# A change to a kernel

A Trainium2 kernel in Tile for eight cores. Each change is traced through the code before it is run; then its result is given, and at the end why.

## The inputs

From the reference program:

~~~python
D_MODEL = 1024
BATCH = 1
SEQ = 512
DEPTH = 2
N_MIXERS = 2
N_NSA_LAYERS = (DEPTH + N_MIXERS - 1) // N_MIXERS
N_DIFF_LAYERS = DEPTH // N_MIXERS
REL_BUCKETS = 32
REL_MAX_DIST = 128
N_BIAS_MAPS = 16
NSA_HEADS = 16
NSA_GROUPS = 4
NSA_HPG = NSA_HEADS // NSA_GROUPS
NSA_HEAD_DIM = D_MODEL // NSA_HEADS
NSA_WIDTH = NSA_HEADS * NSA_HEAD_DIM
NSA_KV = NSA_GROUPS * NSA_HEAD_DIM
CMP_BLOCK = 32
CMP_STRIDE = 16
CMP_HIDDEN = 2 * NSA_HEAD_DIM
SEL_BLOCK = 64
SEL_TOPK = 8
WINDOW = 512
NSA_QBLOCK = 64
NSA_SPLIT_SIZES = [NSA_WIDTH] + [NSA_KV] * 6 + [3 * NSA_HEADS, NSA_WIDTH]
NSA_IN = sum(NSA_SPLIT_SIZES)
DIFF_HEADS = 8
DIFF_HALF = D_MODEL // (2 * DIFF_HEADS)
DIFF_VDIM = 2 * DIFF_HALF
DIFF_WIDTH = DIFF_HEADS * DIFF_VDIM
DIFF_IN = 4 * DIFF_WIDTH
DIFF_QBLOCK = 128
NEG = -1e30
BIG = 1e9
EPS = 1e-6
kernel_name = "hybrid_nsa_diffattn_sandwich"
_drawn_inputs = setup_float32
def setup_float32(seed: int = 0) -> dict:
    key = jax.random.key(0)
    ks = jax.random.split(key, 20)
    nrm = jax.random.normal
    f32 = jnp.float32
    A, Bn = N_NSA_LAYERS, N_DIFF_LAYERS
    ld = CMP_BLOCK * NSA_HEAD_DIM
    return {
        "x": nrm(ks[0], (BATCH, SEQ, D_MODEL), f32),
        "rel_bias_table": 0.3 * nrm(ks[1], (REL_BUCKETS, N_BIAS_MAPS), f32),
        "norm_pre": 1.0 + 0.05 * nrm(ks[2], (DEPTH, D_MODEL), f32),
        "norm_post": 1.0 + 0.05 * nrm(ks[3], (DEPTH, D_MODEL), f32),
        "nsa_w_in": nrm(ks[4], (A, D_MODEL, NSA_IN), f32) * D_MODEL ** -0.5,
        "nsa_cmp_pe_k": 0.5 * nrm(ks[5], (A, CMP_BLOCK, NSA_HEAD_DIM), f32),
        "nsa_cmp_w1_k": nrm(ks[6], (A, ld, CMP_HIDDEN), f32) * ld ** -0.5,
        "nsa_cmp_w2_k": nrm(ks[7], (A, CMP_HIDDEN, NSA_HEAD_DIM), f32) * CMP_HIDDEN ** -0.5,
        "nsa_cmp_pe_v": 0.5 * nrm(ks[8], (A, CMP_BLOCK, NSA_HEAD_DIM), f32),
        "nsa_cmp_w1_v": nrm(ks[9], (A, ld, CMP_HIDDEN), f32) * ld ** -0.5,
        "nsa_cmp_w2_v": nrm(ks[10], (A, CMP_HIDDEN, NSA_HEAD_DIM), f32) * CMP_HIDDEN ** -0.5,
        "nsa_w_out": nrm(ks[11], (A, NSA_WIDTH, D_MODEL), f32) * NSA_WIDTH ** -0.5,
        "diff_w_in": nrm(ks[12], (Bn, D_MODEL, DIFF_IN), f32) * D_MODEL ** -0.5,
        "diff_lambda_q1": 0.1 * nrm(ks[13], (Bn, DIFF_HALF), f32),
        "diff_lambda_k1": 0.1 * nrm(ks[14], (Bn, DIFF_HALF), f32),
        "diff_lambda_q2": 0.1 * nrm(ks[15], (Bn, DIFF_HALF), f32),
        "diff_lambda_k2": 0.1 * nrm(ks[16], (Bn, DIFF_HALF), f32),
        "diff_subln": 1.0 + 0.05 * nrm(ks[17], (Bn, DIFF_WIDTH), f32),
        "diff_w_out": nrm(ks[18], (Bn, DIFF_WIDTH, D_MODEL), f32) * DIFF_WIDTH ** -0.5,
    }
def setup_float32(seed=0):
    import zlib
    import numpy as np
    out = dict(_drawn_inputs(seed))
    spreads = {}
    factors = {'diff_lambda_k1': 2.86, 'diff_lambda_k2': 3.076}
    for name, (base, spread) in spreads.items():
        noise = np.random.default_rng([zlib.crc32(name.encode()), seed]).standard_normal(out[name].shape)
        drawn = base * np.exp(spread * noise) if base else spread * noise
        out[name] = __import__('jax').numpy.asarray(drawn.astype(out[name].dtype))
    for name, factor in factors.items():
        out[name] = (out[name] * factor).astype(out[name].dtype)
    return out
def setup_inputs():
    return {k: jnp.asarray(v).astype(jnp.bfloat16) for k, v in setup_float32(0).items()}
~~~

## The kernel

This version passes the check below. Lines that stand in the diff are not repeated here, as marked.

~~~python
import math
import numpy as np
import ml_dtypes
from concourse import mybir
import concourse.bass as bass
BF = mybir.dt.bfloat16
F32 = mybir.dt.float32
AF = mybir.ActivationFunctionType
OP = mybir.AluOpType
AX = mybir.AxisListType
RG = [list(range(8))]
MESH = ("core_a", "core_b", "hbm")
EPS = 1e-6
NEG = -1e30
LAMBDA_INIT = 0.8 - 0.6 * math.exp(-0.3)
NJ = 1040
J0 = 32
WX = 872
XNEAR = 225
def input_shard_spec():
    return {"rel_bias_table": (None, MESH)}
def _rel_bucket(n):
    n = np.maximum(n, 0)
    nf = np.maximum(n, 1).astype(np.float32)
    large = 16 + (np.log(nf / np.float32(16)) / np.float32(math.log(8.0)) * np.float32(16)).astype(np.int32)
    return np.where(n < 16, n, np.minimum(large, 31))
def _consts():
    dist = 512 - np.arange(NJ)
    onehot = np.zeros((33, NJ), np.float32)
    for j, d in enumerate(dist):
        onehot[32 if d < 0 else int(_rel_bucket(np.array(d))), j] = 1.0
    rev = np.zeros((128, 2, 128), np.float32)
    for p in range(128):
        for hh in range(2):
            rev[p, hh, 127 - (hh * 64 + p % 64)] = 1.0
    ident = np.eye(128, dtype=np.float32)
    m = np.arange(128)
    quad = (m[:, None] % 32 == m[None, :] % 32).astype(np.float32)
    blk = np.zeros((128, 4), np.float32)
    for p in range(128):
        if p % 32 != 31:
            blk[p, p // 32] = 1.0
    anyc = np.ones((128, 1), np.float32)
    anyc[:31, 0] = 0.0
    onehot[31, :] -= 1.0
    f = np.concatenate([quad, blk, anyc], axis=1)
    b = np.concatenate([rev.reshape(128, 256), ident], axis=1).astype(ml_dtypes.bfloat16)
    return onehot.astype(ml_dtypes.bfloat16), b, f
def kernel(tc, ins, outs):
    nc = tc.nc
    V, A, G, PE = nc.vector, nc.scalar, nc.gpsimd, nc.tensor
    onehot_np, cb_np, cf_np = _consts()
    onehot_d = nc.inline_tensor(onehot_np, name="c_onehot")
    cb_d = nc.inline_tensor(cb_np, name="c_bf")
    cf_d = nc.inline_tensor(cf_np, name="c_f32")
    rv_d = nc.dram_tensor("rv_scratch", [2, NJ], BF)
    x = ins["x"][0]
    w_in = ins["nsa_w_in"][0].rearrange("(k p) c -> p k c", p=128)
    dw_in = ins["diff_w_in"][0].rearrange("(k p) c -> p k c", p=128)
    with tc.sbuf_pool(name="sb", bufs=1) as sb, \
         tc.psum_pool(name="p_s", bufs=4) as p_s, \
         tc.psum_pool(name="p_m", bufs=2) as p_m, \
         tc.psum_pool(name="p_o", bufs=2) as p_o, \
         tc.manual_schedule(engines={mybir.EngineType.PE}):
        def T(shape, dt, name):
            return sb.tile(shape, dt, name=name)
        def MM(shape, name, dt=F32):
            return p_m.tile(shape, dt, name=name, tag="mm")
        def SS(shape, name, dt=F32):
            return p_s.tile(shape, dt, name=name, tag="ss")
        def OO(shape, name):
            return p_o.tile(shape, F32, name=name, tag="oo")
        warm = T([128, 512], BF, "warm")
        V.memset(warm[:], 0.0)
        ones = T([128, 128], BF, "ones")
        V.memset(ones[:], 1.0)
        mhalf = T([128, 4], F32, "mhalf")
# ... lines 78 to 87 stand in the diff
        V.memset(Pc[:], 0.0)
        gp8 = T([8, 128], BF, "gp8")
        oneh = T([33, NJ], BF, "oneh")
        cb = T([128, 384], BF, "cb")
        cf = T([128, 133], F32, "cf")
        xn = T([128, 4, 1024], BF, "xn")
        W1 = T([128, 8, 646], BF, "W1")
        A.dma_start(out=tab[0:32, :], in_=ins["rel_bias_table"][:, :])
        A.dma_start(out=oneh[:], in_=onehot_d[:, :])
        A.dma_start(out=gp8[:], in_=ins["norm_pre"][0].rearrange("(k p) -> k p", p=128))
        nc.sync.dma_start(out=cb[:], in_=cb_d[:, :])
        for t in range(4):
            nc.sync.dma_start(out=xn[:, t, :], in_=x[128 * t:128 * t + 128, :])
        pid = nc.partition_id()
        grp = pid // 2
        w_kv = w_in[:, :, 1024:2560].rearrange("p k (s c) -> p k s c", s=6)
        def load_kv(dst, first, step):
            for i in range(2):
# ... lines 106 to 158 stand in the diff
        pb = [MM([128, 512], "pb0"), MM([128, 512], "pb1"), OO([128, 512], "pb2")]
        heat(4, pb[0], 512)
        rv = T([2, NJ], BF, "rv")
        WT = T([128, 2, WX], BF, "WT")
        for i, (a, b) in enumerate(((0, 512), (512, 1024), (1024, NJ))):
            PE.matmul(pb[i][0:2, 0:b - a], lhsT=tab[:, :], rhs=oneh[:, a:b], start=True, stop=True, skip_group_check=True)
            if i == 1:
                A.activation(rv[:, a:b], pb[i][0:2, 0:b - a], AF.Copy)
            else:
                V.tensor_copy(rv[:, a:b], pb[i][0:2, 0:b - a])
        G.dma_start(out=rv_d[:, :], in_=rv[:])
        def rsqrt_mean(src, width, name, n=1):
            v = T([128, n], F32, name + "_v")
            r = T([128, n], F32, name + "_r")
            V.tensor_scalar(v[:], src, 1.0 / width, EPS, op0=OP.mult, op1=OP.add)
            G.tensor_tensor(r[:], v[:], mhalf[:, 0:n], op=OP.pow)
            return r
        pgp = p_o.tile([128, 8], BF, name="pgp", tag="oo")
        PE.transpose(pgp[:], gp8[:], ident[0:8, 0:8])
        gpf = T([128, 8], F32, "gpf")
        V.tensor_copy(gpf[:], pgp[:])
        xg = T([128, 8, 512], BF, "xg")
        xj = T([128, 1024], BF, "xj")
        sx = T([128, 4], F32, "sx")
        rn = T([128, 4], F32, "rn")
        rh = T([128, 4], F32, "rh")
        rq = T([128, 4], F32, "rq")
        rhi = T([128, 4], BF, "rhi")
        rlo = T([128, 4], F32, "rlo")
        dg = T([128, 2, 4, 128], BF, "dg")
        for v in range(2):
            tx = [SS([128, 4, 256], "tx", BF) for i in range(2)]
            for tt in range(2):
                t = 2 * v + tt
# ... lines 193 to 214 stand in the diff
        kvc = T([128, 544], BF, "kvc")
        rb = T([128, 512], F32, "rb")
        def proj1(p_, c0, v):
            for k in range(8):
                PE.matmul(p_[:, 256 * v:256 * v + 256], lhsT=W1[:, k, c0:c0 + 128], rhs=xg[:, k, 256 * v:256 * v + 256],
                          start=(k == 0), stop=(k == 7), skip_group_check=True)
        pq_ = MM([128, 512], "pq")
        heat(2, pq_, 512)
        proj1(pq_, 0, 0)
        proj1(pq_, 0, 1)
        pk_ = MM([128, 512], "pk")
        proj1(pk_, 256, 0)
        prb = OO([128, 512], "prb")
        for v in range(2):
            c = slice(256 * v, 256 * v + 256)
            for i in range(2):
                PE.matmul(prb[:, c], lhsT=ones[:], rhs=dg[:, i, 2 * v:2 * v + 2].rearrange("p a b -> p (a b)"),
                          start=(i == 0), stop=(i == 1), skip_group_check=True)
            A.activation(rb[:, c], prb[:, c], AF.Copy)
        proj1(pk_, 256, 1)
        V.scalar_tensor_tensor(qT[:], pq_[:], 0.125, rb[:], op0=OP.mult, op1=OP.mult)
        V.tensor_tensor(KA[:], pk_[:], rb[:], op=OP.mult)
# ... lines 237 to 279 stand in the diff
        def natural1(t):
            p_ = MM([128, 262], "pnat")
# ... lines 282 to 375 stand in the diff
                PE.transpose(pt[:, i, :], src[:, 2 * hv + i, :], ident)
            oT = T([128, 8, 32], BF, name + "_oT")
            V.tensor_copy(oT[:].rearrange("p s f -> p (s f)"), pt[:].rearrange("p a b -> p (a b)"))
            oA = T([128, 8, 32], BF, name + "_oA")
            with tc.collective(replica_groups=RG, shared_outs=[oA[:]], sems=1, stream=name) as cc:
                (recv,) = cc.sems
                inc = cc.remote_dma_broadcast_einops(oA[:], oT[:], remote_sem=recv, rearrange="R p S f -> S p R f")
                cc.wait_inc(recv, inc, acquire=[oA[:]])
            return oA
        def allgather(dst, src, pat, name):
            with tc.collective(replica_groups=RG, shared_outs=[dst[:]], sems=1, stream=name) as cc:
# ... lines 387 to 428 stand in the diff
            u2T = T([128, 8, 32], BF, "u2T%d" % hv)
            V.tensor_copy(u2T[:].rearrange("p (q j) t -> p j q t", q=4), pt[:].rearrange("p j (q t) -> p j q t", q=4))
            U[hv] = T([128, 8, 8, 32], BF, "U%d" % hv)
            allgather(U[hv], u2T, "R p k f -> S p k R f", "ag%d" % hv)
        q2 = T([128, 512], BF, "q2")
        k2 = T([128, 512], BF, "k2")
        tz2 = T([128, 4, 128], F32, "tz2")
        z2 = T([128, 4, 128], F32, "z2")
        subh = T([128, 128], F32, "subh")
        def proj2(hv, i):
            u, dst = U[hv], (q2, k2)[i]
            p_ = MM([128, 256], "pproj2")
            for k in range(8):
                PE.matmul(p_[:], lhsT=D1[:, k, i, :], rhs=u[:, k, :, :].rearrange("p a b -> p (a b)"), start=(k == 0), stop=(k == 7))
            A.activation(dst[:, 256 * hv:256 * hv + 256], p_[:], AF.Copy, scale=0.125 if i == 0 else 1.0)
        def natural2(t):
            u, tt = U[t // 2], t % 2
            p_ = MM([128, 256], "pnat2")
# ... lines 447 to 554 stand in the diff
~~~

## The check

Each version is built for the chip and then run in the instruction-level simulator with its race detector on. The run must end, and the outputs must be finite and agree with the reference within bounds. A version can fail by a data race, a semaphore race, a deadlock, NaN or inf, wrong values, a read of memory that it has not written, or a refusal by the build. The simulator fills memory that was never written with NaN and refuses most reads of bytes that still belong to an earlier tile. Tile gives a tile its slot at its first write; tiles of one tag take their slots in the order in which the code first writes them, while other ready work may be reordered; a deadlock over slots is found when the kernel is built.

## Change 1, to the kernel above

~~~diff
--- before.py
+++ after.py
@@ -78,10 +78,8 @@
         V.memset(mhalf[:], -0.5)
         tab = T([33, 2], BF, "tab")
         V.memset(tab[32:33, :], NEG)
-        Vn = T([128, 4, 2, 65], BF, "Vn")
-        V.memset(Vn[:, :, :, 64:65], 1.0)
-        V2 = T([128, 4, 129], BF, "V2")
-        V.memset(V2[:, :, 128:129], 1.0)
+        Vn = T([128, 4, 128], BF, "Vn")
+        V2 = T([128, 4, 128], BF, "V2")
         hs = T([128, 2, 32], F32, "hs")
         V.memset(hs[:], 0.0)
         Pc = T([128, 2, 4, 32], BF, "Pc")
@@ -106,53 +104,15 @@
                 nc.sync.dma_start(out=W1[:, :, dst + 64 * i:dst + 64 * i + 64], in_=w_kv[:, :, first + i * step, bass.ds(grp * 64, 64)])
         nc.sync.dma_start(out=W1[:, :, 0:128], in_=w_in[:, :, bass.ds(pid * 128, 128)])
         load_kv(256, 2, 2)
-        load_kv(128, 0, 1)
         load_kv(384, 3, 2)
         nc.sync.dma_start(out=W1[:, :, 512:640], in_=w_in[:, :, bass.ds(pid * 128 + 2608, 128)])
         nc.sync.dma_start(out=W1[:, :, 640:646], in_=w_in[:, :, bass.ds(pid * 6 + 2560, 6)])
+        load_kv(128, 0, 1)
         rev = cb[:, 0:256].rearrange("p (a b) -> p a b", a=2)
         ident = cb[:, 256:384]
         quad = cf[:, 0:128]
         blk = cf[:, 128:132]
         anyc = cf[:, 132:133]
-        C1 = T([128, 32, 128], BF, "C1")
-        for i, s in enumerate("kv"):
-            nc.sync.dma_start(out=C1[64 * i:64 * i + 64, :, :],
-                              in_=ins["nsa_cmp_w1_" + s][0].rearrange("(j d) h -> d j h", d=64))
-        nc.sync.dma_start(out=cf[:], in_=cf_d[:, :])
-        pe = T([32, 128], BF, "pe")
-        W2k = T([128, 2, 64], BF, "W2k")
-        W2v = T([128, 64], BF, "W2v")
-        for i, s in enumerate("kv"):
-            nc.sync.dma_start(out=pe[:, 64 * i:64 * i + 64], in_=ins["nsa_cmp_pe_" + s][0])
-        for i in range(2):
-            nc.sync.dma_start(out=W2k[:, i, :], in_=ins["nsa_cmp_w2_k"][0])
-        nc.sync.dma_start(out=W2v[:], in_=ins["nsa_cmp_w2_v"][0])
-        WO = T([128, 8, 1024], BF, "WO")
-        wo_r = ins["nsa_w_out"][0].rearrange("(k p) c -> p k c", p=128)
-        for i in range(4):
-            nc.sync.dma_start(out=WO[:, 2 * i:2 * i + 2, :], in_=wo_r[:, 2 * i:2 * i + 2, :])
-        xres = T([128, 2, 256], BF, "xres")
-        gpost = T([128, 2, 256], BF, "gpost")
-        gpre2 = T([128, 256], BF, "gpre2")
-        for q in range(4):
-            sl = slice(32 * q, 32 * q + 32)
-            cs = slice(256 * q, 256 * q + 256)
-            nc.sync.dma_start(out=xres[sl, :, :], in_=x.rearrange("(v t) c -> t v c", v=2)[bass.ds(pid * 32, 32), :, cs])
-            nc.sync.dma_start(out=gpost[sl, :, :], in_=ins["norm_post"][:, cs].unsqueeze(0).to_broadcast([32, 2, 256]))
-            nc.sync.dma_start(out=gpre2[sl, :], in_=ins["norm_pre"][1, cs].unsqueeze(0).to_broadcast([32, 256]))
-        D1 = T([128, 8, 4, 128], BF, "D1")
-        def load_d1(i):
-            nc.sync.dma_start(out=D1[:, :, i, :], in_=dw_in[:, :, bass.ds(pid * 128 + 1024 * i, 128)])
-        load_d1(0)
-        load_d1(1)
-        lamv = T([128, 4, 64], BF, "lamv")
-        for i, n in enumerate(("q1", "k1", "q2", "k2")):
-            nc.sync.dma_start(out=lamv[:, i, :], in_=ins["diff_lambda_" + n][0:1, :].to_broadcast([128, 64]))
-        sub = T([128, 128], BF, "sub")
-        nc.sync.dma_start(out=sub[:], in_=ins["diff_subln"][0:1, bass.ds(pid * 128, 128)].to_broadcast([128, 128]))
-        WO2 = T([128, 8, 1024], BF, "WO2")
-        wo2_r = ins["diff_w_out"][0].rearrange("(k p) c -> p k c", p=128)
         def heat(n, tile, width):
             for _ in range(n):
                 PE.matmul(tile[:, 0:width], lhsT=warm[:, 0:128], rhs=warm[:, 0:width], start=True, stop=True, skip_group_check=True)
@@ -193,22 +153,65 @@
                 A.activation(xj[:], xn[:, t, :], AF.Square, accum_out=sx[:, t:t + 1])
                 for k in range(8):
                     PE.transpose(tx[k // 4][:, k % 4, 128 * tt:128 * tt + 128], xn[:, t, 128 * k:128 * k + 128], ident)
-            for k in range(8):
-                V.tensor_scalar(xg[:, k, 256 * v:256 * v + 256], tx[k // 4][:, k % 4, :], gpf[:, k:k + 1], None, op0=OP.mult)
             c = slice(2 * v, 2 * v + 2)
             r_ = rsqrt_mean(sx[:, c], 1024, "rn%d" % v, 2)
-            V.tensor_copy(rn[:, c], r_[:])
+            for k in range(8):
+                if v == 1 and k in (2, 5, 7):
+                    A.activation(xg[:, k, 256 * v:256 * v + 256], tx[k // 4][:, k % 4, :], AF.Copy, scale=gpf[:, k:k + 1])
+                else:
+                    V.tensor_scalar(xg[:, k, 256 * v:256 * v + 256], tx[k // 4][:, k % 4, :], gpf[:, k:k + 1], None, op0=OP.mult)
+            if v == 0:
+                for h in range(2):
+                    base = rv_d[h:h + 1, J0:J0 + 1]
+                    src = bass.AP(tensor=base.tensor, offset=base.offset, ap=[[1, 64], [64, 2], [1, WX]])
+                    G.dma_start(out=WT[64 * h:64 * h + 64, :, :], in_=src)
             V.tensor_copy(rhi[:, c], r_[:])
             V.tensor_tensor(rlo[:, c], r_[:], rhi[:, c], op=OP.subtract)
             for t in range(2 * v, 2 * v + 2):
-                V.tensor_scalar(dg[:, 0, t, :], ident, rn[:, t:t + 1], None, op0=OP.mult)
+                V.tensor_scalar(dg[:, 0, t, :], ident, r_[:, t - 2 * v:t - 2 * v + 1], None, op0=OP.mult)
                 A.activation(dg[:, 1, t, :], ident, AF.Copy, scale=rlo[:, t:t + 1])
-        G.tensor_scalar(rh[:], rn[:], 0.5, None, op0=OP.mult)
-        G.tensor_scalar(rq[:], rn[:], 0.25, None, op0=OP.mult)
-        for h in range(2):
-            base = rv_d[h:h + 1, J0:J0 + 1]
-            src = bass.AP(tensor=base.tensor, offset=base.offset, ap=[[1, 64], [64, 2], [1, WX]])
-            G.dma_start(out=WT[64 * h:64 * h + 64, :, :], in_=src)
+            G.tensor_copy(rn[:, c], r_[:])
+            G.tensor_scalar(rh[:, c], r_[:], 0.5, None, op0=OP.mult)
+            G.tensor_scalar(rq[:, c], r_[:], 0.25, None, op0=OP.mult)
+        C1 = T([128, 32, 128], BF, "C1")
+        G.memset(C1[:, 0, 0:1], 0.0)
+        for i, s in enumerate("kv"):
+            nc.sync.dma_start(out=C1[64 * i:64 * i + 64, :, :],
+                              in_=ins["nsa_cmp_w1_" + s][0].rearrange("(j d) h -> d j h", d=64))
+        nc.sync.dma_start(out=cf[:], in_=cf_d[:, :])
+        pe = T([32, 128], BF, "pe")
+        W2k = T([128, 2, 64], BF, "W2k")
+        W2v = T([128, 64], BF, "W2v")
+        for i, s in enumerate("kv"):
+            nc.sync.dma_start(out=pe[:, 64 * i:64 * i + 64], in_=ins["nsa_cmp_pe_" + s][0])
+        for i in range(2):
+            nc.sync.dma_start(out=W2k[:, i, :], in_=ins["nsa_cmp_w2_k"][0])
+        nc.sync.dma_start(out=W2v[:], in_=ins["nsa_cmp_w2_v"][0])
+        WO = T([128, 8, 1024], BF, "WO")
+        wo_r = ins["nsa_w_out"][0].rearrange("(k p) c -> p k c", p=128)
+        for i in range(4):
+            nc.sync.dma_start(out=WO[:, 2 * i:2 * i + 2, :], in_=wo_r[:, 2 * i:2 * i + 2, :])
+        xres = T([128, 2, 256], BF, "xres")
+        gpost = T([128, 2, 256], BF, "gpost")
+        gpre2 = T([128, 256], BF, "gpre2")
+        for q in range(4):
+            sl = slice(32 * q, 32 * q + 32)
+            cs = slice(256 * q, 256 * q + 256)
+            nc.sync.dma_start(out=xres[sl, :, :], in_=x.rearrange("(v t) c -> t v c", v=2)[bass.ds(pid * 32, 32), :, cs])
+            nc.sync.dma_start(out=gpost[sl, :, :], in_=ins["norm_post"][:, cs].unsqueeze(0).to_broadcast([32, 2, 256]))
+            nc.sync.dma_start(out=gpre2[sl, :], in_=ins["norm_pre"][1, cs].unsqueeze(0).to_broadcast([32, 256]))
+        D1 = T([128, 8, 4, 128], BF, "D1")
+        def load_d1(i):
+            nc.sync.dma_start(out=D1[:, :, i, :], in_=dw_in[:, :, bass.ds(pid * 128 + 1024 * i, 128)])
+        load_d1(0)
+        load_d1(1)
+        lamv = T([128, 4, 64], BF, "lamv")
+        for i, n in enumerate(("q1", "k1", "q2", "k2")):
+            nc.sync.dma_start(out=lamv[:, i, :], in_=ins["diff_lambda_" + n][0:1, :].to_broadcast([128, 64]))
+        sub = T([128, 128], BF, "sub")
+        nc.sync.dma_start(out=sub[:], in_=ins["diff_subln"][0:1, bass.ds(pid * 128, 128)].to_broadcast([128, 128]))
+        WO2 = T([128, 8, 1024], BF, "WO2")
+        wo2_r = ins["diff_w_out"][0].rearrange("(k p) c -> p k c", p=128)
         qT = T([128, 512], BF, "qT")
         KA = T([128, 512], BF, "KA")
         KB = T([128, 512], BF, "KB")
@@ -237,43 +240,57 @@
         V.tensor_copy(KB[0:64, :], KA[64:128, :])
         A.activation(KB[64:128, :], KA[0:64, :], AF.Copy)
         pkv_ = MM([128, 512], "pkv")
-        for v in range(2):
-            proj1(pkv_, 128, v)
-        V.tensor_tensor(kvc[:, 0:512], pkv_[:], rb[:], op=OP.mult)
-        def scores(q, kk, t, name):
-            n = 128 * (t + 1)
-            S = [SS([128, 512], "S") for h in range(2)]
-            for h in range(2):
-                PE.matmul(S[h][:, 0:n], lhsT=q[64 * h:64 * h + 64, 128 * t:128 * t + 128],
-                          rhs=kk[h][64 * h:64 * h + 64, 0:n], start=True, stop=False)
-            a = max(0, n - 256)
-            x0 = XNEAR + (128 if t == 0 else 0)
-            for hh in range(2):
+        class Att:
+            def __init__(self, q, kk, t, name):
+                self.t, self.name = t, name
+                n = 128 * (t + 1)
+                S = [SS([128, 512], "S") for h in range(2)]
                 for h in range(2):
-                    PE.matmul(S[h][:, a:n], lhsT=rev[64 * h:64 * h + 64, hh, :],
-                              rhs=WT[64 * h:64 * h + 64, hh, x0:x0 + n - a], start=False, stop=(hh == 1))
-            P = T([128, 2, n], BF, "P" + name)
-            for h in range(2):
-                nm = T([128, 1], F32, "nm%s%d" % (name, h))
-                V.tensor_reduce(nm[:], S[h][:, 0:n], axis=AX.X, op=OP.max, negate=True)
-                A.activation(P[:, h, :], S[h][:, 0:n], AF.Exp, bias=nm[:, 0:1])
-            return P
-        def ptrans(P, t, name, act=False):
-            m = 2 * (t + 1)
-            tp = MM([128, m, 128], "tp", BF)
-            Pf = P[:].rearrange("p a b -> p (a b)")
-            for i in range(m):
-                PE.transpose(tp[:, i, :], Pf[:, 128 * i:128 * i + 128], ident)
-            PT = T([128, m, 128], BF, "PT" + name)
-            if act:
-                A.activation(PT[:], tp[:], AF.Copy)
-            else:
-                V.tensor_copy(PT[:], tp[:])
-            return PT
+                    PE.matmul(S[h][:, 0:n], lhsT=q[64 * h:64 * h + 64, 128 * t:128 * t + 128],
+                              rhs=kk[h][64 * h:64 * h + 64, 0:n], start=True, stop=False)
+                a = max(0, n - 256)
+                x0 = XNEAR + (128 if t == 0 else 0)
+                for hh in range(2):
+                    for h in range(2):
+                        PE.matmul(S[h][:, a:n], lhsT=rev[64 * h:64 * h + 64, hh, :],
+                                  rhs=WT[64 * h:64 * h + 64, hh, x0:x0 + n - a], start=False, stop=(hh == 1))
+                self.P = T([128, 2, n], BF, "P" + name)
+                self.l = T([128, 2], F32, "l" + name)
+                for h in range(2):
+                    nm = T([128, 1], F32, "nm%s%d" % (name, h))
+                    V.tensor_reduce(nm[:], S[h][:, 0:n], axis=AX.X, op=OP.max, negate=True)
+                    A.activation(self.P[:, h, :], S[h][:, 0:n], AF.Exp, bias=nm[:, 0:1], accum_out=self.l[:, h:h + 1])
+            def transpose(self, num):
+                t, name = self.t, self.name
+                co = T([128, 2], F32, "co" + name)
+                V.reciprocal(co[:], self.l[:])
+                V.tensor_tensor(co[:], co[:], num, op=OP.mult)
+                m = 2 * (t + 1)
+                tp = MM([128, m, 128], "tp", BF)
+                self.PT = T([128, m, 128], BF, "PT" + name)
+                for h in range(2):
+                    V.tensor_scalar(self.P[:, h, :], self.P[:, h, :], co[:, h:h + 1], None, op0=OP.mult)
+                    for i in range(t + 1):
+                        PE.transpose(tp[:, h * (t + 1) + i, :], self.P[:, h, 128 * i:128 * i + 128], ident)
+                if t < 2:
+                    A.activation(self.PT[:], tp[:], AF.Copy)
+                else:
+                    V.tensor_copy(self.PT[:, 0:t + 1, :], tp[:, 0:t + 1, :])
+                    A.activation(self.PT[:, t + 1:m, :], tp[:, t + 1:m, :], AF.Copy)
+            def values(self, out, vt):
+                t = self.t
+                for h in range(2):
+                    for kt in range(t + 1):
+                        PE.matmul(out(h), lhsT=self.PT[:, h * (t + 1) + kt, :], rhs=vt(kt), start=False, stop=False, skip_group_check=True)
+        def open_o(name):
+            O = OO([128, 2, 128], name)
+            PE.matmul(O[:].rearrange("p a b -> p (a b)"), lhsT=warm[:, 0:128], rhs=warm[:, 0:256], start=True, stop=False, skip_group_check=True)
+            return O
         kks = {1: (KA, KB), 2: (KB, KA)}
-        P1 = {}
-        def scores1(b, t):
-            P1[b, t] = scores(qT, kks[b], t, "a%d%d" % (b, t))
+        att = {}
+        O1 = {}
+        def S1(b, t):
+            att[b, t] = Att(qT, kks[b], t, "a%d%d" % (b, t))
         tz = T([128, 4, 134], F32, "tz")
         zs = T([128, 4, 128], F32, "zs")
         gr = T([128, 4, 6], F32, "gr")
@@ -282,94 +299,87 @@
             for k in range(8):
                 PE.matmul(p_[:], lhsT=xg[:, k, 128 * t:128 * t + 128], rhs=W1[:, k, 384:646], start=(k == 0), stop=(k == 7))
             A.activation(tz[:, t, :], p_[:, 128:262], AF.Tanh, scale=rh[:, t:t + 1])
-            A.activation(Vn[:, t, :, 0:64], p_[:, 0:128].rearrange("p (a b) -> p a b", a=2), AF.Copy, scale=rn[:, t:t + 1])
+            A.activation(Vn[:, t, :], p_[:, 0:128], AF.Copy, scale=rn[:, t:t + 1])
             V.scalar_tensor_tensor(zs[:, t, :], tz[:, t, 0:128], 1.0, p_[:, 128:256], op0=OP.add, op1=OP.mult)
             G.tensor_scalar(gr[:, t, :], tz[:, t, 128:134], 1.0, rq[:, t:t + 1], op0=OP.add, op1=OP.mult)
-        ob = T([128, 4, 2, 64], F32, "ob")
-        og = T([128, 4, 128], BF, "og")
-        def pv1(t):
-            O = OO([128, 2, 2, 65], "O")
-            for b in (1, 2):
-                PT = ptrans(P1[b, t], t, "a%d%d" % (b, t), b == 2)
-                for h in range(2):
-                    for kt in range(t + 1):
-                        PE.matmul(O[:, b - 1, h, :], lhsT=PT[:, h * (t + 1) + kt, :], rhs=Vn[:, kt, b - 1, :],
-                                  start=(kt == 0), stop=(kt == t), skip_group_check=True)
-            co = T([128, 2, 2], F32, "co%d" % t)
-            V.reciprocal(co[:], O[:, :, :, 64])
-            V.tensor_tensor(co[:], co[:], gr[:, t, :].rearrange("p (h b) -> p b h", h=2)[:, 1:3, :], op=OP.mult)
-            for h in range(2):
-                A.activation(ob[:, t, h, :], O[:, 0, h, 0:64], AF.Copy, scale=co[:, 0, h:h + 1])
-                V.scalar_tensor_tensor(ob[:, t, h, :], O[:, 1, h, 0:64], co[:, 1, h:h + 1], ob[:, t, h, :], op0=OP.mult, op1=OP.add)
+        def tp1(b, t):
+            att[b, t].transpose(gr[:, t, b:b + 4:3])
+        def pv1(b, t):
+            if t // 2 not in O1:
+                O1[t // 2] = open_o("O1")
+            att[b, t].values(lambda h: O1[t // 2][:, t % 2, 64 * h:64 * h + 64], lambda kt: Vn[:, kt, 64 * (b - 1):64 * b])
         he = T([128, 2, 32], F32, "he")
         hb = T([128, 2, 32], BF, "hb")
         kcT = T([128, 32], BF, "kcT")
         hv4 = T([128, 4, 32], BF, "hv4")
-        V4 = T([128, 4, 65], BF, "V4")
+        V4 = T([128, 4, 64], BF, "V4")
         cm = T([128, 2, 4], F32, "cm")
+        cl = T([128, 2, 4], F32, "cl")
         cs_ = T([128, 2, 4, 31], F32, "cs_")
         PcT = T([128, 2, 128], BF, "PcT")
-        def compress_a():
+        ph = {}
+        def kvc_half(v):
+            proj1(pkv_, 128, v)
+            if v == 1:
+                V.tensor_tensor(kvc[:, 0:512], pkv_[:], rb[:], op=OP.mult)
+        def compress_pe():
             ppe = MM([128, 32], "ppe", BF)
             PE.transpose(ppe[:, :], pe[:, :], ident[0:32, 0:32])
             V.tensor_copy(kvc[:, 512:544], ppe[:, :])
-            ph = [OO([128, 33], "ph") for i in range(2)]
-            for j in range(32):
+        def compress_a(j0, j1):
+            if j0 == 0:
+                ph[0] = SS([128, 2, 33], "ph")
+                PE.matmul(ph[0][:].rearrange("p a b -> p (a b)"), lhsT=warm[:, 0:128], rhs=warm[:, 0:66], start=True, stop=False, skip_group_check=True)
+            for j in range(j0, j1):
                 for i in range(2):
-                    PE.matmul(ph[i][:], lhsT=C1[64 * i:64 * i + 64, j, :],
-                              rhs=kvc[64 * i:64 * i + 64, j:j + 513:16], start=(j == 0), stop=(j == 31))
-            for i in range(2):
-                hpe = T([128, 1], F32, "hpe%d" % i)
-                V.tensor_copy(hpe[:], ph[i][:, 32:33])
-                V.tensor_scalar(hs[:, i, 0:31], ph[i][:, 0:31], hpe[:, 0:1], None, op0=OP.add)
-            A.activation(he[:], hs[:], AF.Tanh, scale=0.5)
-            V.scalar_tensor_tensor(hb[:], he[:], 1.0, hs[:], op0=OP.add, op1=OP.mult)
+                    PE.matmul(ph[0][:, i, :], lhsT=C1[64 * i:64 * i + 64, j, :],
+                              rhs=kvc[64 * i:64 * i + 64, j:j + 513:16], start=False, stop=(j == 31), skip_group_check=True)
+            if j1 == 32:
+                V.tensor_copy(hpe[:], ph[0][:, :, 32:33])
+                V.tensor_tensor(hs[:, :, 0:31], ph[0][:, :, 0:31], hpe[:].to_broadcast([128, 2, 31]), op=OP.add)
+                A.activation(he[:], hs[:], AF.Tanh, scale=0.5)
+                V.scalar_tensor_tensor(hb[:], he[:], 1.0, hs[:], op0=OP.add, op1=OP.mult)
+        hpe = T([128, 2, 1], F32, "hpe")
         def compress_b():
-            pk = MM([128, 32], "pkc")
-            PE.matmul(pk[:], lhsT=W2k[:].rearrange("p a b -> p (a b)"), rhs=hb[:, 0, :], start=True, stop=True)
-            V.tensor_scalar(kcT[:], pk[:], 0.5, None, op0=OP.mult)
+            pkc = MM([128, 96], "pkc")
+            PE.matmul(pkc[:, 0:32], lhsT=W2k[:].rearrange("p a b -> p (a b)"), rhs=hb[:, 0, :], start=True, stop=True, skip_group_check=True)
+            V.tensor_scalar(kcT[:], pkc[:, 0:32], 0.5, None, op0=OP.mult)
             V.tensor_scalar(hv4[:], hb[:, 1:2, :].to_broadcast([128, 4, 32]), 0.5, None, op0=OP.mult)
-            pv = MM([128, 64], "pvc")
-            PE.matmul(pv[:], lhsT=hv4[:].rearrange("p a b -> p (a b)"), rhs=W2v[:], start=True, stop=True)
-            V.tensor_tensor(V4[:, :, 0:64], pv[:].unsqueeze(1).to_broadcast([128, 4, 64]),
+            PE.matmul(pkc[:, 32:96], lhsT=hv4[:].rearrange("p a b -> p (a b)"), rhs=W2v[:], start=True, stop=True, skip_group_check=True)
+            V.tensor_tensor(V4[:], pkc[:, 32:96].unsqueeze(1).to_broadcast([128, 4, 64]),
                             blk.unsqueeze(2).to_broadcast([128, 4, 64]), op=OP.mult)
-            V.tensor_copy(V4[:, :, 64], blk)
         def compress_c():
-            Sc = [OO([128, 4, 32], "Sc") for h in range(2)]
+            Sc = SS([128, 2, 4, 32], "Sc")
+            PE.matmul(Sc[:].rearrange("p a b c -> p (a b c)"), lhsT=warm[:, 0:128], rhs=warm[:, 0:256], start=True, stop=False, skip_group_check=True)
             for t in range(4):
                 for h in range(2):
-                    PE.matmul(Sc[h][:, t, 0:31], lhsT=qT[64 * h:64 * h + 64, 128 * t:128 * t + 128],
-                              rhs=kcT[64 * h:64 * h + 64, 0:31], start=True, stop=False, skip_group_check=True)
+                    PE.matmul(Sc[:, h, t, 0:31], lhsT=qT[64 * h:64 * h + 64, 128 * t:128 * t + 128],
+                              rhs=kcT[64 * h:64 * h + 64, 0:31], start=False, stop=False, skip_group_check=True)
                 for hh in range(2):
                     xc = 384 - 128 * t
                     for h in range(2):
-                        PE.matmul(Sc[h][:, t, 0:31], lhsT=rev[64 * h:64 * h + 64, hh, :],
+                        PE.matmul(Sc[:, h, t, 0:31], lhsT=rev[64 * h:64 * h + 64, hh, :],
                                   rhs=WT[64 * h:64 * h + 64, hh, xc:xc + 481:16],
                                   start=False, stop=(hh == 1), skip_group_check=True)
-            for h in range(2):
-                V.tensor_reduce(cm[:, h, :], Sc[h][:, :, 0:31], axis=AX.X, op=OP.max)
-                V.tensor_tensor(cs_[:, h], Sc[h][:, :, 0:31], cm[:, h, :].unsqueeze(2).to_broadcast([128, 4, 31]), op=OP.subtract)
-            A.activation(Pc[:, :, :, 0:31], cs_[:], AF.Exp)
+            V.tensor_reduce(cm[:], Sc[:, :, :, 0:31], axis=AX.X, op=OP.max)
+            V.tensor_tensor(cs_[:], Sc[:, :, :, 0:31], cm[:].unsqueeze(3).to_broadcast([128, 2, 4, 31]), op=OP.subtract)
+            A.activation(cs_[:], cs_[:], AF.Exp)
+            V.tensor_reduce(cl[:], cs_[:], axis=AX.X, op=OP.add)
+            V.reciprocal(cl[:], cl[:])
+            V.tensor_tensor(cl[:], cl[:], gr[:].rearrange("p t (h b) -> p h t b", h=2)[:, :, :, 0], op=OP.mult)
+            V.tensor_scalar(cl[:, :, 0], cl[:, :, 0], anyc, None, op0=OP.mult)
+            V.tensor_tensor(Pc[:, :, :, 0:31], cs_[:], cl[:].unsqueeze(3).to_broadcast([128, 2, 4, 31]), op=OP.mult)
         def compress_d():
             ptc = MM([128, 2, 128], "ptc", BF)
             for h in range(2):
                 PE.transpose(ptc[:, h, :], Pc[:, h].rearrange("p a b -> p (a b)"), ident)
             V.tensor_copy(PcT[:], ptc[:])
-        def pvc(v):
-            O = OO([128, 2, 2, 65], "Oc")
-            for tt in range(2):
-                for h in range(2):
-                    PE.matmul(O[:, tt, h, :], lhsT=PcT[:, h, :], rhs=V4[:, 2 * v + tt, :], start=True, stop=True, skip_group_check=True)
-            co = T([128, 2, 2], F32, "cc%d" % v)
-            V.reciprocal(co[:], O[:, :, :, 64])
-            V.tensor_tensor(co[:], co[:], gr[:, 2 * v:2 * v + 2, :].rearrange("p t (h b) -> p t h b", h=2)[:, :, :, 0], op=OP.mult)
-            if v == 0:
-                V.tensor_scalar(co[:, 0, :], co[:, 0, :], anyc, None, op0=OP.mult)
-            for tt in range(2):
-                t = 2 * v + tt
-                for h in range(2):
-                    V.scalar_tensor_tensor(ob[:, t, h, :], O[:, tt, h, 0:64], co[:, tt, h:h + 1], ob[:, t, h, :], op0=OP.mult, op1=OP.add)
-            V.tensor_tensor(og[:, 2 * v:2 * v + 2, :], ob[:, 2 * v:2 * v + 2].rearrange("p t a b -> p t (a b)"), zs[:, 2 * v:2 * v + 2, :], op=OP.mult)
+        og = T([128, 4, 128], BF, "og")
+        def pvc(t):
+            O = O1[t // 2]
+            for h in range(2):
+                PE.matmul(O[:, t % 2, 64 * h:64 * h + 64], lhsT=PcT[:, h, :], rhs=V4[:, t, :], start=False, stop=True, skip_group_check=True)
+            V.tensor_tensor(og[:, t, :], O[:, t % 2, :], zs[:, t, :], op=OP.mult)
         def send_heads(src, hv, name):
             pt = MM([128, 2, 128], name + "_pt", BF)
             for i in range(2):
@@ -387,42 +397,58 @@
                 (recv,) = cc.sems
                 inc = cc.remote_dma_broadcast_einops(dst[:], src[:], remote_sem=recv, repeat=pat)
                 cc.wait_inc(recv, inc, acquire=[dst[:]])
-        def row_rstd(src, name):
-            pr = MM([128, 1], name + "_p")
-            PE.matmul(pr[:], lhsT=quad, rhs=src, start=True, stop=True)
-            return rsqrt_mean(pr[:], 1024, name)
-        def out_proj(oA, wo, layer, name, hot=0):
-            y = MM([128, 256], name + "_y")
-            heat(hot, y, 256)
-            for r in range(8):
-                for q in range(4):
-                    PE.matmul(y[32 * q:32 * q + 32, :], lhsT=oA[:, r, :], rhs=wo[:, r, 256 * q:256 * q + 256],
-                              start=(r == 0), stop=(r == 7), skip_group_check=True, tile_position=(0, 32 * q))
-            junk = T([128, 256], BF, name + "_junk")
-            ss = T([128, 1], F32, name + "_ss")
-            A.activation(junk[:], y[:], AF.Square, accum_out=ss[:])
-            gy = T([128, 256], F32, name + "_gy")
-            V.tensor_tensor(gy[:], y[:], gpost[:, layer, :], op=OP.mult)
-            return gy, ss
-        def add_norm(gy, ss, resid, odt, name):
-            r1 = row_rstd(ss[:], name + "_n")
-            res = T([128, 256], odt, name + "_res")
-            V.scalar_tensor_tensor(res[:], gy[:], r1[:, 0:1], resid, op0=OP.mult, op1=OP.add)
-            return res
+        class Out:
+            def __init__(self, oA, wo, layer, name):
+                self.oA, self.wo, self.layer, self.name = oA, wo, layer, name
+                self.y = MM([128, 256], name + "_y")
+            def mm(self, r0, r1):
+                for r in range(r0, r1):
+                    for q in range(4):
+                        PE.matmul(self.y[32 * q:32 * q + 32, :], lhsT=self.oA[:, r, :], rhs=self.wo[:, r, 256 * q:256 * q + 256],
+                                  start=(r == 0), stop=(r == 7), skip_group_check=True, tile_position=(0, 32 * q))
+            def squares(self):
+                name = self.name
+                junk = T([128, 256], BF, name + "_junk")
+                self.ss = T([128, 1], F32, name + "_ss")
+                A.activation(junk[:], self.y[:], AF.Square, accum_out=self.ss[:])
+                self.gy = T([128, 256], F32, name + "_gy")
+                V.tensor_tensor(self.gy[:], self.y[:], gpost[:, self.layer, :], op=OP.mult)
+            def rstd(self):
+                pr = MM([128, 1], self.name + "_p")
+                PE.matmul(pr[:], lhsT=quad, rhs=self.ss[:], start=True, stop=True)
+                self.r = rsqrt_mean(pr[:], 1024, self.name + "_n")
+            def add(self, resid, odt):
+                res = T([128, 256], odt, self.name + "_res")
+                V.scalar_tensor_tensor(res[:], self.gy[:], self.r[:, 0:1], resid, op0=OP.mult, op1=OP.add)
+                return res
         x1 = {}
         U = {}
         u2 = {}
-        ss2 = {}
-        def bound_a(hv, gy, ss):
-            x1[hv] = add_norm(gy, ss, xres[:, hv, :], F32, "o1%d" % hv)
-            junk2 = T([128, 256], BF, "junk2%d" % hv)
-            ss2[hv] = T([128, 1], F32, "ss2%d" % hv)
-            A.activation(junk2[:], x1[hv][:], AF.Square, accum_out=ss2[hv][:])
-        def bound_b(hv):
-            r2 = row_rstd(ss2[hv][:], "n2%d" % hv)
+        s3 = {}
+        def xsq(hv):
+            s3[hv] = T([128, 3], F32, "s3%d" % hv)
+            jx = T([128, 256], BF, "jx%d" % hv)
+            A.activation(jx[:], xres[:, hv, :], AF.Square, accum_out=s3[hv][:, 2:3])
+        def cross(hv, o):
+            jx = T([128, 256], BF, "jy%d" % hv)
+            A.activation(jx[:], o.gy[:], AF.Square, accum_out=s3[hv][:, 0:1])
+            jz = T([128, 256], F32, "jz%d" % hv)
+            V.tensor_tensor_reduce(out=jz[:], in0=o.gy[:], in1=xres[:, hv, :], scale=2.0, scalar=0.0, op0=OP.mult, op1=OP.add, accum_out=s3[hv][:, 1:2])
+        def second_norm(hv, o):
+            name = "n2%d" % hv
+            p3 = MM([128, 3], name + "_p")
+            PE.matmul(p3[:], lhsT=quad, rhs=s3[hv][:], start=True, stop=True)
+            p3s = T([128, 3], F32, name + "_s")
+            V.tensor_copy(p3s[:], p3[:])
+            w = T([128, 1], F32, name + "_w")
+            r = o.r[:, 0:1]
+            V.scalar_tensor_tensor(w[:], p3s[:, 0:1], r, p3s[:, 1:2], op0=OP.mult, op1=OP.add)
+            V.scalar_tensor_tensor(w[:], w[:], r, p3s[:, 2:3], op0=OP.mult, op1=OP.add)
+            r2 = rsqrt_mean(w[:], 1024, name)
+            x1[hv] = o.add(xres[:, hv, :], F32)
             u2[hv] = T([128, 2, 128], BF, "u2%d" % hv)
             V.scalar_tensor_tensor(u2[hv][:].rearrange("p a b -> p (a b)"), x1[hv][:], r2[:, 0:1], gpre2[:], op0=OP.mult, op1=OP.mult)
-        def bound_c(hv):
+        def send_u(hv):
             pt = MM([128, 2, 128], "pu2", BF)
             for j in range(2):
                 PE.transpose(pt[:, j, :], u2[hv][:, j, :], ident)
@@ -447,108 +473,141 @@
             for k in range(8):
                 PE.matmul(p_[:], lhsT=u[:, k, 4 * tt:4 * tt + 4, :].rearrange("p a b -> p (a b)"), rhs=D1[:, k, 2:4, :], start=(k == 0), stop=(k == 7))
             A.activation(tz2[:, t, :], p_[:, 128:256], AF.Tanh, scale=0.5)
-            V.tensor_copy(V2[:, t, 0:128], p_[:, 0:128])
+            V.tensor_copy(V2[:, t, :], p_[:, 0:128])
             V.scalar_tensor_tensor(z2[:, t, :], tz2[:, t, :], 1.0, p_[:, 128:256], op0=OP.add, op1=OP.mult)
             G.tensor_tensor(z2[:, t, :], z2[:, t, :], subh[:], op=OP.mult)
         lp = T([128, 2, 64], F32, "lp")
         le = T([128, 2], F32, "le")
-        nlam = T([128, 1], F32, "nlam")
+        mapw = T([128, 2], F32, "mapw")
         def lam():
             G.tensor_scalar(subh[:], sub[:], 0.5 * (1.0 - LAMBDA_INIT), None, op0=OP.mult)
             for i in range(2):
                 G.tensor_tensor(lp[:, i, :], lamv[:, 2 * i, :], lamv[:, 2 * i + 1, :], op=OP.mult)
             V.tensor_reduce(le[:], lp[:], axis=AX.X, op=OP.add)
             A.activation(le[:], le[:], AF.Exp)
-            V.tensor_tensor(nlam[:], le[:, 1:2], le[:, 0:1], op=OP.subtract)
-            V.tensor_scalar(nlam[:], nlam[:], -LAMBDA_INIT, None, op0=OP.add)
+            G.memset(mapw[:, 0:1], 1.0)
+            V.tensor_tensor(mapw[:, 1:2], le[:, 1:2], le[:, 0:1], op=OP.subtract)
+            V.tensor_scalar(mapw[:, 1:2], mapw[:, 1:2], -LAMBDA_INIT, None, op0=OP.add)
         od = T([128, 4, 128], BF, "od")
-        P2 = {}
-        def scores2(t):
-            P2[t] = scores(q2, (k2, k2), t, "d%d" % t)
+        O2 = {}
+        def S2(t):
+            att[3, t] = Att(q2, (k2, k2), t, "d%d" % t)
+        def tp2(t):
+            att[3, t].transpose(mapw[:])
         def pv2(t):
-            O = OO([128, 2, 129], "O2")
-            PT = ptrans(P2[t], t, "d%d" % t)
-            for m in range(2):
-                for kt in range(t + 1):
-                    PE.matmul(O[:, m, :], lhsT=PT[:, m * (t + 1) + kt, :], rhs=V2[:, kt, :],
-                              start=(kt == 0), stop=(kt == t), skip_group_check=True)
-            cd = T([128, 2], F32, "cd%d" % t)
-            V.reciprocal(cd[:], O[:, :, 128])
-            V.tensor_tensor(cd[:, 1:2], cd[:, 1:2], nlam[:], op=OP.mult)
-            a1 = T([128, 128], F32, "a1%d" % t)
-            A.activation(a1[:], O[:, 1, 0:128], AF.Copy, scale=cd[:, 1:2])
-            V.scalar_tensor_tensor(a1[:], O[:, 0, 0:128], cd[:, 0:1], a1[:], op0=OP.mult, op1=OP.add)
+            if t // 2 not in O2:
+                O2[t // 2] = open_o("O2")
+            o = O2[t // 2][:, t % 2, :]
+            att[3, t].values(lambda m: o, lambda kt: V2[:, kt, :])
             jd = T([128, 128], BF, "jd%d" % t)
             sd = T([128, 1], F32, "sd%d" % t)
-            A.activation(jd[:], a1[:], AF.Square, accum_out=sd[:])
+            A.activation(jd[:], o, AF.Square, accum_out=sd[:])
             rd = rsqrt_mean(sd[:], 128, "rd%d" % t)
-            V.scalar_tensor_tensor(od[:, t, :], a1[:], rd[:, 0:1], z2[:, t, :], op0=OP.mult, op1=OP.mult)
+            V.scalar_tensor_tensor(od[:, t, :], o, rd[:, 0:1], z2[:, t, :], op0=OP.mult, op1=OP.mult)
         ov = outs[0][0].rearrange("(v r t) c -> v t r c", v=2, t=32)
-        def finish(hv, gy, ss):
-            fin = add_norm(gy, ss, x1[hv][:], BF, "o2%d" % hv)
+        def finish(hv, o):
+            fin = o.add(x1[hv][:], BF)
             FA = T([128, 8, 256], BF, "FA%d" % hv)
             allgather(FA, fin, "R p f -> S p R f", "fin%d" % hv)
             for q in range(4):
                 eng = nc.sync if q % 2 == 0 else nc.scalar
                 eng.dma_start(out=ov[hv][:, :, 256 * q:256 * q + 256], in_=FA[32 * q:32 * q + 32, :, :])
-        scores1(1, 0)
-        scores1(2, 0)
+        S1(1, 0)
+        S1(2, 0)
         natural1(0)
-        scores1(1, 1)
+        S1(1, 1)
         natural1(1)
-        scores1(2, 1)
-        pv1(0)
-        scores1(1, 2)
-        pv1(1)
-        compress_a()
+        tp1(1, 0)
+        tp1(2, 0)
+        S1(2, 1)
+        kvc_half(0)
+        pv1(1, 0)
+        pv1(2, 0)
+        S1(1, 2)
+        kvc_half(1)
+        tp1(1, 1)
+        tp1(2, 1)
         natural1(2)
+        pv1(1, 1)
+        pv1(2, 1)
+        compress_pe()
+        S1(2, 2)
+        compress_a(0, 16)
+        tp1(1, 2)
+        compress_a(16, 32)
+        S1(1, 3)
+        natural1(3)
         compress_b()
-        scores1(2, 2)
+        tp1(2, 2)
         compress_c()
-        natural1(3)
+        pv1(1, 2)
+        S1(2, 3)
+        pv1(2, 2)
         compress_d()
-        scores1(1, 3)
+        tp1(1, 3)
         pvc(0)
-        pv1(2)
+        pvc(1)
+        pvc(2)
+        pv1(1, 3)
         oA0 = send_heads(og, 0, "a0")
-        scores1(2, 3)
-        gy0, ss0 = out_proj(oA0, WO, 0, "o10")
-        pv1(3)
+        tp1(2, 3)
+        xsq(0)
+        xsq(1)
         lam()
-        pvc(1)
-        bound_a(0, gy0, ss0)
+        pv1(2, 3)
+        pvc(3)
         oA1 = send_heads(og, 1, "a1")
         V.tensor_copy(D1[:, :, 2:4, 0:1].rearrange("p k i c -> p k (i c)"), oA1[:, :, 0:2])
         load_d1(2)
         load_d1(3)
-        bound_b(0)
-        gy1, ss1 = out_proj(oA1, WO, 0, "o11", 6)
-        bound_c(0)
-        bound_a(1, gy1, ss1)
-        bound_b(1)
-        proj2(0, 1)
-        bound_c(1)
+        y0 = Out(oA0, WO, 0, "o10")
+        y0.mm(0, 8)
+        y0.squares()
+        y1 = Out(oA1, WO, 0, "o11")
+        y1.mm(0, 4)
+        y0.rstd()
+        cross(0, y0)
+        y1.mm(4, 8)
+        second_norm(0, y0)
+        y1.squares()
+        y1.rstd()
+        cross(1, y1)
+        second_norm(1, y1)
+        send_u(0)
+        send_u(1)
         V.tensor_copy(WO2[:, :, 0:1], U[1][:, 0, :, 0:1])
         for i in range(4):
             nc.sync.dma_start(out=WO2[:, 2 * i:2 * i + 2, :], in_=wo2_r[:, 2 * i:2 * i + 2, :])
+        proj2(0, 1)
         proj2(0, 0)
-        scores2(0)
+        S2(0)
         natural2(0)
-        scores2(1)
-        natural2(1)
+        S2(1)
         proj2(1, 1)
         proj2(1, 0)
-        scores2(2)
+        tp2(0)
+        S2(2)
+        natural2(1)
         pv2(0)
-        scores2(3)
+        S2(3)
+        tp2(1)
         natural2(2)
         pv2(1)
         natural2(3)
+        tp2(2)
+        oB0 = send_heads(od, 0, "b0")
         pv2(2)
-        oB0 = send_heads(od, 0, "b0")
+        tp2(3)
         pv2(3)
+        w0 = Out(oB0, WO2, 1, "o20")
+        w0.mm(0, 4)
         oB1 = send_heads(od, 1, "b1")
-        gy0, ss0 = out_proj(oB0, WO2, 1, "o20")
-        finish(0, gy0, ss0)
-        gy1, ss1 = out_proj(oB1, WO2, 1, "o21", 2)
-        finish(1, gy1, ss1)
+        w0.mm(4, 8)
+        w0.squares()
+        w0.rstd()
+        finish(0, w0)
+        w1 = Out(oB1, WO2, 1, "o21")
+        w1.mm(0, 8)
+        w1.squares()
+        w1.rstd()
+        finish(1, w1)
~~~

### Trace

1. Hunks in order.
   - Setup: `Vn` and `V2` lose the ones column.
   - Loads: `load_kv(128, 0, 1)` moves later, and the block from `C1` to `WO2` moves below the xg loop, with a new `G.memset(C1[:, 0, 0:1], 0.0)`.
   - xg loop: three v=1 copies go to ScalarE, the `WT` DMAs move into v=0, and `rn`, `rh`, `rq` are written per half by GpSimd.
   - Scores: class `Att` keeps exp sums in `l` and scales P before transposing. `open_o` zeroes a bank in tag "oo".
   - `natural1`, `tp1`, `pv1`: `O1` holds both branches of two tiles.
   - Compression: `ph` becomes one "ss" tile `[128, 2, 33]`, `Sc` one "ss" tile `[128, 2, 4, 32]`, and `pkc` merges two "mm" tiles. Normalisation moves before `Pc`.
   - `pvc(t)` accumulates into `O1`.
   - `Out`, `cross`, `second_norm`: new norm algebra over `s3`.
   - Second layer: `mapw`, `O2`, `pv2`.
   - Call order: rewritten.

2. Are the moved loads and halves still written before they are read? `rh[:, c]` and `rq[:, c]` are written for c = 0:2 and 2:4 and read at column t by `natural1(t)`, after the loop. `dg[:, 0, t, :]` reads `r_[:, t - 2 * v]`, index 0 or 1 of a two-column tile. `C1`'s memset touches one column, and the two DMAs then cover all 128 partitions. The furthest element of a `WT` read is 32 + 63 + 64 + 871 = 1030, inside NJ = 1040. This closes.

3. Are the coefficient slices right? `gr[:, t, b:b + 4:3]` gives columns 1,4 for b=1 and 2,5 for b=2, which is h*3+b. `natural1(t)` precedes every `tp1(b, t)`: `natural1(0)` before `tp1(1, 0)`, `natural1(2)` before `tp1(1, 2)`, `natural1(3)` before `tp1(1, 3)`. `compress_c` needs `gr` for all four t and follows `natural1(3)`. `lam()` writes both `mapw` columns before the first `tp2(0)`. This closes.

4. Can "mm" (two slots) deadlock? `pkv_` is first written in `kvc_half(0)`. Until `kvc_half(1)` only `pv1` and `S1` run, and neither takes an "mm" tile. `y0` and `y1` hold both slots until `y0.squares()`, whose reads free `y0` for the rstd `pr`. `p3` follows `pr` while `y1` is still open, so two slots suffice. `w0` stays open across `send_heads(od, 1, "b1")`, which takes one slot for `pt`. The largest `tp` is 8·128·2 = 2048 bytes, one bank. No cycle.

5. Can "oo" (two slots) deadlock? The order is pb2, pgp, prb, O1 for t=0,1, O1 for t=2,3, O2, O2. The second O1 takes prb's slot, whose readers were the `rb` copies. The first O2 takes the slot of O1 for t=0,1, last read in `pvc(1)`. No cycle. "ss" has four slots: `ph` stays open only over `tp1(1, 2)`, which takes no "ss" tile, and `Sc` is consumed within `compress_c` before `S1(2, 3)`.

6. Do the written bits hold in O1? `open_o` runs zero weights with `start=True` over columns 0 to 255, then every later matmul has `start=False`. The Trainium skill's PSUM page says such a matmul adds where the bit is set. The opener set every column used, and no later `start=True` lands in that bank. The operands use all 128 rows: `lhsT=self.PT[:, ...]`, `PcT[:, h, :]`. This closes.

7. `ph` next. The old code had `ph = [OO([128, 33], "ph") for i in range(2)]`, one bank per i. The new line is `ph[0] = SS([128, 2, 33], "ph")`: 66 fp32, 264 bytes, one bank. The matmul is `PE.matmul(ph[0][:, i, :], lhsT=C1[64 * i:64 * i + 64, j, :], rhs=kvc[64 * i:64 * i + 64, j:j + 513:16], start=False, ...)`.
   At j=0, i=0 it takes rows 0 to 63 and writes columns 0 to 32; i=1 takes rows 64 to 127 and writes columns 33 to 65. At j=16 and j=31 the pair is the same. Consecutive instructions thus come from two row tiles of the array, with outputs on all 128 partitions of one bank.

8. Does anything keep the two apart? The Trainium skill's PSUM page says different row tiles cannot access one bank at the same time, that software must synchronise them, and that two such writes into one bank and quadrant raise a collision at four or more fp32 columns. Here each has 33. Its tensor engine page says matmuls in distinct row groups run concurrently, starting about 4 ns apart, so finishing in program order is not separation. Disjoint columns do not help, since the unit is bank by quadrant. Tile gives two TensorE instructions queue order only, and its exception is exactly row tiles sharing a PSUM tile. The pair has no operand dependency and no wait between its members. The suspicion stands.

9. `Sc` repeats it. Formerly one tile per h; now `Sc = SS([128, 2, 4, 32], "Sc")`, 1024 bytes, one bank. `qT[64 * h:64 * h + 64, ...]` writes `Sc[:, h, t, 0:31]` for h=0 then h=1, 31 columns each, and the `rev` loop alternates h as well. `Att` by contrast keeps `S = [SS([128, 512], "S") for h in range(2)]`, one bank per row tile.

10. Is the compressed softmax right otherwise? `cs_` is exponentiated, summed into `cl`, inverted, multiplied by the gate, and `cl[:, :, 0]` by `anyc`. A fully masked row gives equal scores, exp 1 and sum 31, so no division by zero. `Pc` column 31 keeps its memset zero. Sound.

11. Is the norm algebra right? `w` becomes s0·r² + s1·r + s2, with s1 = 2·Σ gy·x by `scale=2.0`, the expansion of Σ(gy·r + x)². `quad` sums the four column quarters. All three `s3` columns are written: `xsq` the third, `cross` the first two. Sound.

12. Do the sends read finished halves? `send_heads(og, 0, ...)` follows `pvc(0)` and `pvc(1)`; the second follows `pvc(3)`, after `pv1(2, 3)`. `send_heads(od, 0, "b0")` follows `pv2(1)`, and "b1" follows `pv2(3)`. Each collective keeps its own stream and semaphore.

13. Weighing: the arithmetic, slots and write order close. What remains is the two bank merges. The `ph` pair in `compress_a(0, 16)` is met first, back to back on every schedule because PE order is manual; `Sc` follows. The forecast is a PSUM bank conflict between TensorE row tiles, reported as a race. The remaining doubt is whether the check models row-tile concurrency.

Verdict before the run: it fails with a data race (chance of passing: 13 in 100).

### Result

The version failed with a data race.

~~~text
concourse.bass_interp.WorkerRaceCondition: Worker process crashed during simulation: 1 (exit code 1), 2 (exit code 1), 3 (exit code 1), 4 (exit code 1), 5 (exit code 1), 6 (exit code 1), 7 (exit code 1), 8 (exit code 1)
Worker 1 raised bass_rust.PsumBankConflict: PSUM bank conflict (core 0): PE WRITE(ph_598) and the earlier PE WRITE(ph_598) both use PSUM bank 0, partitions 0-31, and nothing orders them: the earlier instruction is PE instruction #364 and engine PE is only synchronized with PE instructions through #348. PSUM collision: two Tensor Engine matmuls from different row tiles (stationary operands at SBUF partitions 0 and 64, tiling mode 64x128) write the same PSUM bank quadrant (partitions 0-127 and 0-127) without ordering. The PE array runs different row tiles of one tiling mode concurrently; on trn2 [cut]
Prior Instruction I-600 :  PE Matmult wait:S[DVE_88]>=66 out=[dt.float32@ph_598_set:[[66, 128], [1, 33]]] in=[dt.bfloat16@kvc_312_set:[[544, 64], [16, 33]], dt.bfloat16@C1_265_set:[[4096, 64], [1, 128]]] start_tensor_calc=False stop_tensor_calc=False tile_size=(64, 128) tile_position=(0, 0) ldweights=False  layer=timed_kernel
Current Instruction I-601 :  PE Matmult out=[dt.float32@ph_598_set+33:[[66, 128], [1, 33]]] in=[dt.bfloat16@kvc_312_set+34816:[[544, 64], [16, 33]], dt.bfloat16@C1_265_set+262144:[[4096, 64], [1, 128]]] start_tensor_calc=False stop_tensor_calc=False tile_size=(64, 128) tile_position=(64, 0) ldweights=False  layer=timed_kernel
Prior Instruction Traceback:
File "kernel.py", line 535, in kernel
compress_a(0, 16)
File "kernel.py", line 335, in compress_a
PE.matmul(ph[0][:, i, :], lhsT=C1[64 * i:64 * i + 64, j, :],
~~~

## Trying a fix

Steps 7 and 8 found it: I-600 and I-601 are the `j=0` pair, at tile positions (0, 0) and (64, 0), both writing `ph_598` in bank 0; PE is synchronised only through #348, short of #364. Each row tile needs its own bank, also in step 9's `Sc`.

~~~diff
--- before.py
+++ after.py
@@ -329,13 +329,14 @@
         def compress_a(j0, j1):
             if j0 == 0:
-                ph[0] = SS([128, 2, 33], "ph")
-                PE.matmul(ph[0][:].rearrange("p a b -> p (a b)"), lhsT=warm[:, 0:128], rhs=warm[:, 0:66], start=True, stop=False, skip_group_check=True)
+                for i in range(2):
+                    ph[i] = SS([128, 33], "ph")
             for j in range(j0, j1):
                 for i in range(2):
-                    PE.matmul(ph[0][:, i, :], lhsT=C1[64 * i:64 * i + 64, j, :],
-                              rhs=kvc[64 * i:64 * i + 64, j:j + 513:16], start=False, stop=(j == 31), skip_group_check=True)
+                    PE.matmul(ph[i][:], lhsT=C1[64 * i:64 * i + 64, j, :],
+                              rhs=kvc[64 * i:64 * i + 64, j:j + 513:16], start=(j == 0), stop=(j == 31), skip_group_check=True)
             if j1 == 32:
-                V.tensor_copy(hpe[:], ph[0][:, :, 32:33])
-                V.tensor_tensor(hs[:, :, 0:31], ph[0][:, :, 0:31], hpe[:].to_broadcast([128, 2, 31]), op=OP.add)
+                for i in range(2):
+                    V.tensor_copy(hpe[:, i, :], ph[i][:, 32:33])
+                    V.tensor_scalar(hs[:, i, 0:31], ph[i][:, 0:31], hpe[:, i, :], None, op0=OP.add)
                 A.activation(he[:], hs[:], AF.Tanh, scale=0.5)
                 V.scalar_tensor_tensor(hb[:], he[:], 1.0, hs[:], op0=OP.add, op1=OP.mult)
@@ -350,18 +351,18 @@
                             blk.unsqueeze(2).to_broadcast([128, 4, 64]), op=OP.mult)
         def compress_c():
-            Sc = SS([128, 2, 4, 32], "Sc")
-            PE.matmul(Sc[:].rearrange("p a b c -> p (a b c)"), lhsT=warm[:, 0:128], rhs=warm[:, 0:256], start=True, stop=False, skip_group_check=True)
+            Sc = [SS([128, 4, 32], "Sc") for h in range(2)]
             for t in range(4):
                 for h in range(2):
-                    PE.matmul(Sc[:, h, t, 0:31], lhsT=qT[64 * h:64 * h + 64, 128 * t:128 * t + 128],
-                              rhs=kcT[64 * h:64 * h + 64, 0:31], start=False, stop=False, skip_group_check=True)
+                    PE.matmul(Sc[h][:, t, 0:31], lhsT=qT[64 * h:64 * h + 64, 128 * t:128 * t + 128],
+                              rhs=kcT[64 * h:64 * h + 64, 0:31], start=True, stop=False, skip_group_check=True)
                 for hh in range(2):
                     xc = 384 - 128 * t
                     for h in range(2):
-                        PE.matmul(Sc[:, h, t, 0:31], lhsT=rev[64 * h:64 * h + 64, hh, :],
+                        PE.matmul(Sc[h][:, t, 0:31], lhsT=rev[64 * h:64 * h + 64, hh, :],
                                   rhs=WT[64 * h:64 * h + 64, hh, xc:xc + 481:16],
                                   start=False, stop=(hh == 1), skip_group_check=True)
-            V.tensor_reduce(cm[:], Sc[:, :, :, 0:31], axis=AX.X, op=OP.max)
-            V.tensor_tensor(cs_[:], Sc[:, :, :, 0:31], cm[:].unsqueeze(3).to_broadcast([128, 2, 4, 31]), op=OP.subtract)
+            for h in range(2):
+                V.tensor_reduce(cm[:, h, :], Sc[h][:, :, 0:31], axis=AX.X, op=OP.max)
+                V.tensor_tensor(cs_[:, h], Sc[h][:, :, 0:31], cm[:, h, :].unsqueeze(2).to_broadcast([128, 4, 31]), op=OP.subtract)
             A.activation(cs_[:], cs_[:], AF.Exp)
             V.tensor_reduce(cl[:], cs_[:], axis=AX.X, op=OP.add)
~~~

Each row tile now writes its own bank. The tag "ss" has four slots: `ph` takes two beside the two of `S1(2, 2)`, and the two `Sc` tiles reuse those of `ph`, already read by Vector. No cycle follows. Each `start=True` clears only its own bank, where earlier column groups are complete. The remaining risk is a second fault in the untested later layer, such as the open sums in `O2`. Chance of passing: 79 in 100.

The patched version passed the check.

The run confirms that separate banks for the two row tiles cure the reported fault; the patched version was not run on a chip. It adds no order beyond need. It gives up the one-bank `ph` and `Sc`, with their zero-weight openers and the Vector operations that covered both halves at once. The rest of the change stays. The `Sc` hunks were not tested alone; the same rule calls for them, since the pairs in `Sc` also come from two row tiles with nothing but queue order between them. The printed code shows no other place to mend.

## Why change 1 failed

The deciding rule comes from the Trainium skill's PSUM page: different row tiles may not write one bank and quadrant together, and software must keep them apart. Before the change the list `ph = [OO([128, 33], "ph") for i in range(2)]` gave each row tile its own bank, and `Sc` was split likewise.

A chip would be harmed too: that page reports an error at four or more fp32 columns, which these writes exceed.

The trace in hindsight. The forecast was right. Steps 7 and 8 decided it: the row tiles and the missing wait are what the message reports.

The first result settles step 13's doubt: the check does model row-tile concurrency. The patched version's pass shows that this check finds no further fault in the rest of the change.

To carry over. When a change packs several matmul outputs into one PSUM tile, compare the start partitions of their stationary operands: outputs from different row tiles of one tiling mode that share a 32-partition quadrant need separate banks or an ordering between them, even where their columns are disjoint.
